# A change to a kernel

A Trainium2 kernel in raw Bass. Each change is traced through the code before it is run; then its result is given, and at the end why.

## The inputs

From the reference program:

~~~python
D_MODEL = 1024
BATCH = 1
SEQ = 512
DEPTH = 1
POOL_WINDOWS = (2, 4, 8, 16)
POOL_GROUPS = len(POOL_WINDOWS)
POOL_GROUP_DIM = D_MODEL // 16
POOL_WIDTH = POOL_GROUPS * POOL_GROUP_DIM
ATTN_PATTERNS = ((128, 1), (512, 4), (2048, 16))
N_ATTN_GROUPS = len(ATTN_PATTERNS)
HEAD_DIM = 64
HEADS_PER_GROUP = 4
N_ATTN_HEADS = N_ATTN_GROUPS * HEADS_PER_GROUP
ATTN_WIDTH = N_ATTN_HEADS * HEAD_DIM
ATTN_OUT_WIDTH = HEADS_PER_GROUP * HEAD_DIM
ROPE_THETA = 10000.0
BLOCK = 128
N_BRANCHES = 2
IN_WIDTH = POOL_WIDTH + 3 * ATTN_WIDTH + N_BRANCHES * D_MODEL
D_FF = ((8 * D_MODEL // 3 + 255) // 256) * 256
N_MOD = 9
EPS = 1e-6
DEPTH_2 = 2
N_MIXERS = 2
N_CONV_LAYERS = (DEPTH_2 + N_MIXERS - 1) // N_MIXERS
N_ATTN_LAYERS = DEPTH_2 // N_MIXERS
CONV_WIDTH = 3
N_HEADS = 16
KV_LATENT = 128
N_IDX_HEADS = 8
IDX_DIM = 64
TOPK_MAX = 256
Q_BLOCK = 128
ATTN_IN_WIDTH = N_HEADS * KV_LATENT + KV_LATENT + N_IDX_HEADS * IDX_DIM + IDX_DIM + N_IDX_HEADS
N_BUCKETS = 32
def setup_inputs(seed=0):
    out = dict(first_inputs(seed))
    for name, value in second_inputs(seed + 1).items():
        if name != "x":
            out[name + "_2"] = value
    return out
def setup_inputs(seed=0):
    import zlib
    import numpy as np
    out = dict(_drawn_inputs(seed))
    spreads = {}
    factors = {'g_norm_ffn1': 4.297,
     'g_norm_mix': 4.205,
     'pool_scale': 2.729,
     'g_norm_ffn2': 4.483,
     'kv_norm_g_2': 8.0,
     'kidx_ln_g_2': 8.0,
     'kidx_ln_b_2': 8.0,
     'router_bg_2': 6.78,
     'router_be_2': 8.0}
    for name, (base, spread) in spreads.items():
        noise = np.random.default_rng([zlib.crc32(name.encode()), seed]).standard_normal(out[name].shape)
        drawn = base * np.exp(spread * noise) if base else spread * noise
        out[name] = __import__('jax').numpy.asarray(drawn.astype(out[name].dtype))
    for name, factor in factors.items():
        out[name] = (out[name] * factor).astype(out[name].dtype)
    return out
~~~

## The kernel

This version passes the check below. Parts that the changes do not touch are left out, as marked.

~~~python
from contextlib import ExitStack
import numpy as np
import concourse.bass as bass
from concourse import mybir
F32 = mybir.dt.float32
I32 = mybir.dt.int32
U32 = mybir.dt.uint32
F32R = mybir.dt.float32r
ALU = mybir.AluOpType
ACT = mybir.ActivationFunctionType
AXX = mybir.AxisListType.X
P = 128
SEQ = 512
D = 1024
KT = D // P
# ... lines 16 to 43 left out
CHUNK = 2048
WBUF = 3
# ... lines 46 to 49 left out
MIX = 22
# ... lines 51 to 105 left out
        self.eng, self.sem, self.n = eng, sem, 0
    def did(self, ins):
        self.n += 1
        ins.then_inc(self.sem, 1)
    def wait(self):
        self.eng.wait_ge(self.sem, self.n)
def build(nc, A, out):
    with ExitStack() as ctx:
# ... lines 114 to 116 left out
        def sem(name):
            if name not in _sems:
                _sems[name] = ctx.enter_context(nc.semaphore(name))
            return _sems[name]
        H = sb("H", [P, KT, SEQ])
        HT = H[:].rearrange("p k s -> p (k s)").rearrange("p (t d) -> p t d", t=TT)
        with nc.sbuf_tensor("U", [P, KT, SEQ], F32) as U:
            pass
# ... lines 125 to 147 left out
        with nc.sbuf_tensor("arena", [P, 28544], F32) as arena, nc.sbuf_tensor("ring", [P, RING, CHUNK], F32) as ring:
            pass
        parts = sb("parts", [P, 28544], F32R)
        ring_low = sb("ring_low", [P, RING, CHUNK], F32R)
        bank = [ctx.enter_context(nc.psum_tensor(f"bank{i}", [P, 512], F32)) for i in range(8)]
        ident = keep[:, CC["ident"]:CC["ident"] + P]
        causal = keep[:, CC["causal"]:CC["causal"] + P]
        before = keep[:, CC["before"]:CC["before"] + P]
# ... lines 156 to 164 left out
                v = v.rearrange("p (a b) -> p a b", a=shape[0])
            if len(shape) == 3:
                v = v.rearrange("p (a b c) -> p a b c", a=shape[0], b=shape[1])
            return v
        def rounded(at, a, b):
            assert at + a * b <= 28544
            return parts[:, at:at + a * b].rearrange("p (a b) -> p a b", a=a)
        def col(name, i=0):
            return par[:, PC[name] + i:PC[name] + i + 1]
        spread = nc.dram_tensor("bias_spread", [P, HEADS2, 640], F32, kind="Internal").ap()
        scratch = nc.dram_tensor("bias_rows", [HEADS2, 640], F32, kind="Internal").ap()
        lnrows = nc.dram_tensor("ln_rows", [8, D], F32, kind="Internal").ap()
        xtok = area(0, TT, D)
        G = area(0, FT, SEQ)
        AC = area(11264, 2, 2, 256)
        UP = (rounded(12288, KT, SEQ), rounded(16384, KT, SEQ))
        UP_MIX = (rounded(4096, KT, SEQ), rounded(9728, KT, SEQ))
        WHI = rounded(20480, WBUF, CHUNK)
        UM = (ring_low[:, 4:6].rearrange("p r c -> p (r c)").rearrange("p (k s) -> p k s", k=KT),
              SEL[:].rearrange("p t d -> p (t d)").rearrange("p (k s) -> p k s", k=KT))
# ... lines 185 to 190 stand in the diff
        V = area(6144, 3, TT, 256)
        S1 = area(9216, 4, 768)
        PT1 = area(12288, 2, 768)
        PB = area(9216, 2, 528)
        PS2 = area(10272, 2, 528)
        PS4 = area(11328, 2, 528)
        PRC = area(12384, 2, SEQ)
        PD = area(13408, 2, SEQ)
        GT = area(14432, 16, SEQ)
        cosT = area(22624, SEQ)
        sinT = area(23136, SEQ)
        band = area(23648, CLASSES, SEQ)
        mod4 = area(25696, P)
        rotm = area(25824, P)
        wpool = area(25952, 2, P)
        YA = area(26208, 2, SEQ)
        YP = area(27232, 2, SEQ)
        RT = area(26208, 2, SEQ)
        RT2 = area(9216, SEQ)
        AC_MIX = area(27232, 2, 2, 256)
# ... lines 211 to 218 left out
        XTH = rounded(0, TT, D)
        XTL = rounded(8192, TT, D)
        SEL32 = SEL.bitcast(F32)
        FIRST = rounded(4096, TT, PAIRS)
# ... lines 223 to 226 left out
        SWT = [rounded(8704 + SEQ * g if g < 7 else 20992, 1, SEQ)[:, 0] for g in range(8)]
        YSH = (rounded(12288, 8, 512), rounded(0, 8, 512))
        YSL = (rounded(16384, 8, 512), rounded(21504, 8, 512))
        BEFORE = rounded(21504, 1, P)[:, 0]
        ONES = rounded(21632, 1, P)[:, 0]
# ... lines 232 to 237 left out
        EA = rounded(23600 + 1024, TT, 64)
        WH = rounded(25648, 2 * TT, 2)
# ... lines 240 to 255 left out
        MASK = rounded(18944, 3, SEQ)
        CAUSAL = rounded(25088, 1, P)
        IDENT = rounded(25216, 1, P)
# ... lines 259 to 292 left out
        def outs(stream, name, w, kts):
            first[name] = len(stream)
            n = 0
            for half in range(2):
                for k0 in range(0, kts, 4):
                    n += 1
                    nk = min(4, kts - k0)
# ... lines 300 to 322 left out
        for c, n in [(7, 4)] + [(c, 6 + 2 * c) for c in range(7)] + [(8, MIX), (9, MIX)]\
                + [(10 + g, MIX + 2 + 2 * g) for g in range(8)]:
# ... lines 325 to 332 left out
        outs(stream_a, "mix_out", A["w_out"], KT)
# ... lines 334 to 365 left out
        for which in "ab":
            for n, slot in enumerate(slots[which]):
                if which == "a" and n == first["branch"]:
                    held[0], held[1], held[4], held[5] = [("mix_tile", MIX + v) for v in (14, 16, 16, 16)]
# ... lines 370 to 376 left out
        splits, split_at = [], {}
        for name, which, ns in [
                ("ffn0", "a", [ffn_at(0, c) + w for c in range(FT // 2) for w in range(2)]),
                ("ffn0_out", "a", range(first["ffn0_out"], first["ffn0_out"] + 12)),
                ("mix", "a", [mix_at[c] for c in (0, 1, 2, 3, 4, 5, 6, 8, 9)]),
                ("gates", "a", [mix_at[10 + g] for g in range(8)]),
                ("mix_out", "a", range(first["mix_out"], first["mix_out"] + 4)),
                ("ffn1", "a", [ffn_at(1, c) + w for c in range(FT // 2) for w in range(2)]),
                ("ffn1_out", "a", range(first["ffn1_out"], first["ffn1_out"] + 12)),
                ("conv", "a", range(first["conv"], first["conv"] + 12)),
                ("conv_out", "a", range(first["conv_out"], first["conv_out"] + 4)),
                ("dsa_q", "b", range(3, 11)),
                ("dsa_out", "b", range(first["dsa_out"], first["dsa_out"] + 8))]:
            split_at[name] = len(splits)
            splits += [(which, n) for n in ns]
        tiles_at, n_ = {}, 0
        for name, m in (("ffn0", KT), ("ffn0_out", 2 * FT), ("mix", KT), ("mix_out", KT), ("ffn1", KT), ("ffn1_out", 2 * FT),
                        ("conv", KT), ("conv_out", KT), ("dsa_q", KT),
                        ("dsa_out", 2 * HEADS2)):
            tiles_at[name] = n_
            n_ += m
        def high(i):
            which, n = splits[i]
# ... lines 400 to 405 stand in the diff
                buf = ring_low[:, g % 2] if g else WHG[:, 0]
            if i >= split_at["dsa_out"]:
                buf = WHI[:, (i - split_at["dsa_out"]) % WBUF, 0:nk * cols]
            if 0 <= i - split_at["dsa_q"] < 8:
                buf = ring_low[:, 2 if (i - split_at["dsa_q"]) % 2 else 5]
            return buf, nk, cols
        def high_free(i):
# ... lines 413 to 418 stand in the diff
                return ("kv_mm", 2)
            which, n = splits[i - (2 if 0 <= g < 8 or 0 <= i - split_at["dsa_q"] < 8 else WBUF)]
            return streams[which][n][3:]
        def both(i):
            buf, nk, cols = high(i)
            which, n = splits[i]
            low = ring_low[:, slots[which][n], 0:nk * cols]
            return [v.rearrange("p (k n) -> p k n", k=nk) for v in (buf, low)]
        def wview(slot, nk, n):
            return ring[:, slot, 0:nk * n].rearrange("p (k n) -> p k n", k=nk)
        def chunk(which, n):
            _, nk, cols, _, _ = streams[which][n]
            return wview(slots[which][n], nk, cols)
        def landed(eng, which, n, more=0):
            eng.wait_ge(sem(f"w_{slots[which][n]}"), 16 * count[which][n] + more)
        ATT = dict(mm=16, s=16, max=16, e=16, ri=16, p=16, tp=8, pt=8, pv=16, y=8)
        OUTS = ("ffn0_out", "mix_out", "ffn1_out", "conv_out", "dsa_out")
        block = ctx.enter_context(nc.Block())
        def ends(eng):
            return [eng.value_load(plan[0:1, c:c + 1], min_val=EXPERTS - 2, max_val=MAX_ROUNDS * EXPERTS - 1)
# ... lines 439 to 506 left out
        def _(pool):
# ... lines 508 to 529 left out
            mixc = sem("mix_const")
# ... lines 531 to 544 left out
            pool.wait_ge(sem("mix_evac"), 6)
# ... lines 546 to 621 left out
        def _(act):
# ... lines 623 to 627 left out
                A_(dst, src, ACT.Copy).then_inc(sem(s), 1)
            act.wait_ge(sem("par"), 16)
            A_(csil[:], par[:, PC["c"]:PC["c"] + KT], ACT.Silu).then_inc(sem("csil"), 1)
            act.wait_ge(sem("x_in"), 16)
            for t in range(TT):
                st.did(A_(U[:, 2 * t:2 * t + 2], xtok[:, t].rearrange("p (a b) -> p a b", a=2), ACT.Square,
                          accum_out=small[:, 60 + t:61 + t]))
            for k in range(KT):
                act.wait_ge(sem("x_tp"), k + 1)
                evac(H[:, k], bank[k % 4][:], "x_h")
            def weights_high(i, j=None, more=0):
                which, n = splits[i]
                landed(act, which, n, more)
                if i >= WBUF and high_free(i):
                    s, v = high_free(i)
                    act.wait_ge(sem(s), v if j is None else j)
                buf, nk, cols = high(i)
                A_(buf, ring[:, slots[which][n], 0:nk * cols], ACT.Copy).then_inc(sem("w_high"), 1)
            def tile_high(dst, src):
                A_(dst, src, ACT.Copy).then_inc(sem("t_high"), 1)
# ... lines 648 to 654 stand in the diff
                            act.wait_ge(sem(name + "_used"), q - 1)
                        k0 = 4 * (q % (n // 2))
                        for k in range(k0, min(k0 + 4, kts)):
# ... lines 658 to 663 stand in the diff
                for k in tiles:
                    act.wait_ge(sem("h"), 8 * (i - 1) + k + 1)
                    A_(U[:, k], H[:, k], ACT.Square).then_inc(sem("squares"), 1)
            def norm(i, shift, split=False):
                if i == 0:
                    act.wait_ge(sem("pool_step"), 4)
                    st.wait()
                A_(small[:, 56:57], epsc[:, 0:1], ACT.Sqrt)
                if i:
                    squares(i, range(4, KT))
                    act.wait_ge(sem("sumsq"), i)
                A_(small[:, 48:52], bank[0][:, 0:4] if i else small[:, 60:64], ACT.Sqrt, scale=1.0 / D,
                   bias=epsc[:, 0:1]).then_inc(sem("root"), 1)
                if i == 0:
                    weights_high(0)
                    weights_high(1)
                if i == 1:
                    weights_high(split_at["mix"])
                for k in range(KT):
                    act.wait_ge(sem("normed"), 8 * i + k + 1)
# ... lines 684 to 693 left out
            def ffn(i):
# ... lines 695 to 699 left out
                weights_high(s0 + 2)
                for j in range(2):
                    tile(j, j)
                weights_high(s0 + 3)
                with act.Fori(0, 3) as it:
                    for r in range(3):
                        more = it * (16 if i else 32)
                        weights_high(s0 + 4 + 2 * r, it * 6 + (base + 2 * r + 2), more)
                        for s in range(2):
                            tile(it * 6 + (2 + 2 * r + s), s)
                        weights_high(s0 + 5 + 2 * r, it * 6 + (base + 2 * r + 4), more)
                weights_high(s0 + 22)
# ... lines 712 to 717 left out
                out_high(f"ffn{i}_out", FT, lambda k: G[:, k], UP, ready, 1 + 2 * i)
# ... lines 719 to 793 left out
            weights_high(split_at["mix"] + 1)
            weights_high(split_at["mix"] + 2)
            for m in range(MIX):
                act.wait_ge(sem("mix_tile"), m + 1)
                src = bank[m % 4][:]
                if m < 4:
                    evac(V[:, 0, m], src[:, 0:256], "mix_evac")
                elif m < 6:
                    evac(PB[:, m - 4, 16:528], src, "mix_evac")
                elif m < 12:
                    act.wait_ge(sem("tables"), 2)
                    evac(Q[:, m - 6], src, "mix_evac")
                elif m < 18:
                    evac(K[:, m - 12], src, "mix_evac")
                else:
                    evac(V[:, 1:3, m - 18], src.rearrange("p (g n) -> p g n", g=2), "mix_evac")
                if m % 2 and 5 <= m < 18:
                    weights_high(split_at["mix"] + (m + 1) // 2)
            weights_high(split_at["gates"] + 1)
# ... lines 813 to 815 left out
            def branch_gate(g):
                act.wait_ge(sem("mix_tile"), MIX + g + 1)
                A_(GT[:, g], bank[7][:], ACT.Sigmoid).then_inc(sem("mix_evac"), 1)
# ... lines 819 to 825 left out
                for s in range(2):
                    u = 2 * p + s
                    act.wait_ge(sem("att_ri"), u + 1)
                    A_(S1[:, u % 4], S1[:, u % 4], ACT.Copy, scale=small[:, 32 + u:33 + u]).then_inc(sem("att_p"), 1)
            def turned(p):
                act.wait_ge(sem("att_tp"), p + 1)
                act.wait_ge(sem("att_pv"), 2 * p)
                for s in range(2):
                    st.did(A_(PT1[:, s, 0:512], bank[4 + s][:], ACT.Copy))
                A_(PT1[:, :, 512:768], bank[6][:].rearrange("p (s n) -> p s n", s=2), ACT.Copy).then_inc(sem("att_pt"), 1)
            exponential(0)
            branch_gate(0)
            scaled(0)
            for p in range(1, 8):
                exponential(p)
                branch_gate(2 * p - 1)
                scaled(p)
                turned(p - 1)
                if p < 7:
                    weights_high(split_at["gates"] + p + 1)
# ... lines 846 to 853 stand in the diff
            ffn(1)
            for i in range(2):
                weights_high(split_at["conv"] + i)
            norm(3, lambda k: epsc[:, 2:3], True)
            weights_high(split_at["conv"] + 2)
            def conv_ready(k):
                act.wait_ge(sem("conv_bc"), k + 1)
                if k == 0:
                    act.wait_ge(sem("conv_b"), 8)
            def residual(g):
                act.wait_ge(sem("side_tp"), g + 2)
                evac(HT[:, g // 2, 512 * (g % 2):512 * (g % 2) + 512], bank[6 + g % 2][:], "side_out")
            for d in range(KT):
                act.wait_ge(sem("conv_c"), d + 1)
                if d >= 2:
                    act.wait_ge(sem("conv_u"), d - 1)
                evac(CG[:, d % 2], bank[3 * (d % 2)][:], "conv_cg")
                if d:
                    residual(d - 1)
                if d % 2:
                    for i in range(3 if d < 7 else 1):
                        weights_high(split_at["conv"] + 3 * (d // 2 + 1) + i)
            residual(7)
            out_high("conv_out", KT, lambda k: BC[:, k], UP, lambda k: conv_ready(k))
# ... lines 878 to 880 left out
            weights_high(split_at["dsa_q"])
# ... lines 882 to 886 left out
            weights_high(split_at["dsa_q"] + 1)
# ... lines 888 to 907 left out
            for h in range(2, HEADS2):
                if h % 2 == 0 and h < 14:
                    weights_high(split_at["dsa_q"] + h // 2 + 1)
                query(h)
            units = [(qb, h) for qb in range(TT) for h in range(HEADS2)]
            for i in range(len(units) + 3):
# ... lines 914 to 933 left out
                if i == 3 * HEADS2:
                    weights_high(split_at["dsa_out"])
            act.wait_ge(sem("att_tp"), ATT["tp"] + 64)
            out_high("dsa_out", HEADS2, lambda k: Q2[:, k], UP,
# ... lines 938 to 942 left out
        def _(dve):
            st = Steps(dve, sem("dve_step"))
            TSc, STT, TTn = nc.vector.tensor_scalar, nc.vector.scalar_tensor_tensor, nc.vector.tensor_tensor
# ... lines 946 to 950 left out
            def ada(n, a, r, more=0, buf=AC):
# ... lines 952 to 954 left out
                elif a >= 4:
                    dve.wait_ge(sem("ada_mm"), a - 3)
                w = chunk("a", n)
                for k in range(KT):
                    acc = buf[:, r % 2, k % 2]
# ... lines 960 to 967 left out
                TTn(buf[:, r % 2, 0], buf[:, r % 2, 0], buf[:, r % 2, 1], ALU.add).then_inc(sem("ada_step"), 1)
            def ada_mod(a, r, at=4):
# ... lines 970 to 974 left out
                TTn(dst, bank[at + r % 2][:, 0:2 * P:P], b, ALU.add).then_inc(sem("ada_mod"), 1)
            def modulated_gains(i):
                a = 24 * i
                g = PC[("g_ffn1", "g_mix", "g_ffn2")[i]]
                st.did(STT(out=gains[:, 8 * i:8 * i + 8], in0=mod[:, a + 8:a + 16], scalar=1.0,
                           in1=par[:, g:g + 8], op0=ALU.add, op1=ALU.mult))
            def modulated_gates(i):
                a = 24 * i
                st.did(TSc(gates[:, 8 * i:8 * i + 8], mod[:, a + 16:a + 24], (0.5, 1.0, 0.5)[i], None, ALU.mult))
            def weights_low(i, j=None):
                dve.wait_ge(sem("w_high"), (i if j is None else j) + 1)
                n = slots[splits[i][0]][splits[i][1]]
                buf, nk, cols = high(i)
                TTn(ring_low[:, n, 0:nk * cols], ring[:, n, 0:nk * cols], buf.bitcast(F32), ALU.subtract)\
                    .then_inc(sem("w_low"), 1)
            def tile_low(m, pair, at, src):
                dve.wait_ge(sem("t_high"), m + 1)
                TTn(pair[1][:, at], src, pair[0][:, at].bitcast(F32), ALU.subtract).then_inc(sem("t_low"), 1)
            def out_low(name, kts, rhs, pair, first_half, presum=None, idle=None, half_at=None):
                n = 2 * -(-kts // 4)
                m = tiles_at[name]
                for q in range(n):
                    if q == 2 and idle:
# ... lines 998 to 1006 stand in the diff
                                tile_low(m, pair, out_slot(name, q) + k - k0, rhs(k))
                            m += 1
                    if presum is not None and q == min(n // 2 + 2, n - 1):
                        dve.wait_ge(sem("squares"), 8 * presum - 4)
                        st.did(TTn(U[:, 0], U[:, 0], U[:, 1], ALU.add))
                        st.did(TTn(U[:, 2], U[:, 2], U[:, 3], ALU.add))
                        st.wait()
                        TTn(U[:, 0], U[:, 0], U[:, 2], ALU.add).then_inc(sem("presum"), 1)
            def roots(i):
                dve.wait_ge(sem("root"), i + 1)
                seq(nc.vector.reciprocal(small[:, 52:56], small[:, 48:52]))
                for t in range(TT):
                    TSc(diag[:, t], ident, small[:, 52 + t:53 + t], None, ALU.mult).then_inc(sem("diag"), 1)
            def norm(i, gain, parts_of=None, shift=None):
                if i:
                    roots(i)
                dve.wait_ge(sem("rstd"), i + 1)
                def rest(k):
                    dve.wait_ge(sem("t_high"), tiles_at[parts_of] + k + 1)
                    high_part = UP[0][:, k].bitcast(F32)
                    if shift is None:
                        i = TTn(UP[1][:, k], U[:, k], high_part, ALU.subtract)
# ... lines 1029 to 1039 left out
            def ffn(i):
                b, g, silu, base, s0 = sem("ffn_b"), sem("ffn_g"), sem("ffn_silu"), FT * i, split_at[f"ffn{i}"]
                def tile(j, r):
# ... lines 1043 to 1045 left out
                    TTn(dst, bank[2 * (r % 2) + 1][:], dst, ALU.mult).then_inc(g, 1)
# ... lines 1047 to 1053 left out
                def pair(c, it, s_next):
                    now = None if it is None else it * 6
                    n = 3 if c in (0, 10) else 2
                    for s in range(2):
                        if i == 0:
                            some_ada(c, it, range(1, n) if s else range(1))
                        if s_next[s] is not None:
                            weights_low(s_next[s], None if it is None else it * 6 + s_next[s])
# ... lines 1062 to 1127 left out
            def angles():
# ... lines 1129 to 1143 left out
                seq(TTn(k1, k1, turn, ALU.add))
# ... lines 1145 to 1158 left out
            weights_low(0)
            weights_low(1)
# ... lines 1161 to 1164 left out
            weights_low(split_at["mix"])
            for k in range(KT):
# ... lines 1167 to 1169 left out
                    dve.wait_ge(sem("mix_tile"), 4)
                tile_low(tiles_at["mix"] + k, UM, k, U[:, k])
            weights_low(split_at["mix"] + 1)
            dve.wait_ge(sem("tables"), 2)
            weights_low(split_at["mix"] + 2)
            for r in range(12):
                if r % 2 == 0:
                    weights_low(split_at["mix"] + (3, 4, 5, 6, 8, 9)[r // 2])
                    if r == 6:
                        weights_low(split_at["mix"] + 7)
                if r % 2 == 0 and r // 2 <= ADA_ALL - ADA_FFN:
                    a = ADA_FFN + r // 2
                    if a < ADA_ALL:
                        ada(ada_mix[a], a, a, buf=AC_MIX)
# ... lines 1184 to 1187 left out
                st.did(TTn(RT[:, 0], t, cosT, ALU.mult))
                st.did(TTn(RT[:, 1], bank[4 + r % 2][:], sinT, ALU.mult))
                st.wait()
                TTn(t, RT[:, 0], RT[:, 1], ALU.add).then_inc(sem("rope"), 1)
# ... lines 1192 to 1215 left out
                    dve.wait_ge(sem("att_s"), u + 1)
                    nc.vector.tensor_reduce(small[:, u:u + 1], S1[:, u % 4], AXX, ALU.max, negate=True)\
                        .then_inc(sem("att_max"), 1)
            def inverse(p):
                for s in range(2):
                    u = 2 * p + s
                    dve.wait_ge(sem("att_e"), u + 1)
                    nc.vector.reciprocal(small[:, 32 + u:33 + u], small[:, 16 + u:17 + u]).then_inc(sem("att_ri"), 1)
            def mixed(p):
                hp, c = p // CLASSES, p % CLASSES
                dve.wait_ge(sem("att_pv"), 2 * p + 2)
                nc.vector.tensor_copy(YA[:, hp, c:SEQ:CLASSES], bank[4][:, 0:P]).then_inc(sem("att_y"), 1)
            weights_low(split_at["gates"] + 1)
            for p in range(8):
                masked(p)
                inverse(p)
                if p:
                    mixed(p - 1)
                if 1 <= p < 7:
                    weights_low(split_at["gates"] + p + 1)
# ... lines 1236 to 1249 stand in the diff
            weights_low(split_at["ffn1"] + 1)
            norm(2, lambda k: gains[:, 16 + k:17 + k], "ffn1", lambda k: mod[:, 48 + k:49 + k])
            ffn(1)
            weights_low(split_at["conv"])
            gated_add("ffn1_out", 6, 16, 1)
            weights_low(split_at["conv"] + 1)
            norm(3, lambda k: col("g_final", k), "conv")
            weights_low(split_at["conv"] + 2)
            st.did(nc.vector.memset(CU[:, :, 0:2], 0.0))
            st.wait()
            for d in range(KT):
                b3 = 3 * (d % 2)
                cu, cv = CU[:, d % 2], CV[:, d % 2]
                dve.wait_ge(sem("conv_cg"), d + 1)
                dve.wait_ge(sem("conv_h"), d + 1)
                TTn(cu[:, 2:SEQ + 2], bank[b3 + 1][:], CG[:, d % 2], ALU.mult).then_inc(sem("conv_u"), 1)
                dve.wait_ge(sem("conv_u"), d + 1)
                seq(TSc(cv, cu[:, 0:SEQ], col("conv_k", d), None, ALU.mult))
                seq(STT(out=cv, in0=cu[:, 1:SEQ + 1], scalar=col("conv_k", 8 + d), in1=cv, op0=ALU.mult, op1=ALU.add))
                seq(STT(out=cv, in0=cu[:, 2:SEQ + 2], scalar=col("conv_k", 16 + d), in1=cv, op0=ALU.mult, op1=ALU.add))
                if d % 2:
                    for i in range(2 if d < 7 else 1):
                        weights_low(split_at["conv"] + 3 * (d // 2 + 1) + i)
                dve.wait_ge(sem("conv_b"), d + 1)
                TTn(BC[:, d], bank[b3 + 2][:], cv, ALU.mult).then_inc(sem("conv_bc"), 1)
                if d % 2 and d < 7:
                    weights_low(split_at["conv"] + 3 * (d // 2 + 1) + 2)
# ... lines 1277 to 1284 left out
            def moe(l):
# ... lines 1286 to 1302 left out
                def leading(values, top, hot):
                    seq(TTn(tie, values, over_8(top), ALU.is_equal))
                    seq(TTn(tie, tie, back4, ALU.mult))
                    seq(nc.vector.tensor_reduce(first_of, tie, AXX, ALU.max))
                    seq(TTn(hot, back4, over_8(first_of), ALU.is_equal))
# ... lines 1308 to 1311 left out
                seq(TTn(LG, bank[0][:, 0:4 * 72].rearrange("p (t n) -> p t n", t=TT),
# ... lines 1313 to 1317 left out
                seq(TTn(pairs(tmp), pairs(choice), over_e(oh), ALU.mult))
# ... lines 1319 to 1324 left out
                seq(TTn(oh12, oh1, oh2, ALU.add))
                TTn(pairs(EA), over_e(oh), over_g(oh12), ALU.mult).then_inc(sem("moe_ea"), 1)
                TTn(dif, best2, best1, ALU.subtract).then_inc(sem("moe_m"), 1)
                st.did(TTn(pairs(E0), over_e(oh), over_g(oh1), ALU.mult))
                st.did(TTn(pairs(E1), over_e(oh), over_g(oh2), ALU.mult))
# ... lines 1330 to 1333 left out
                seq(TTn(startf, cum, cnt, ALU.subtract))
                seq(TTn(RN, bank[5][:, 0:256].rearrange("p (t n) -> p t n", t=TT),
                        startf.unsqueeze(1).broadcast_to([P, TT, 64]), ALU.add))
                st.did(TTn(tmp, E0, RN, ALU.mult))
                seq(TTn(E1, E1, RN, ALU.mult))
# ... lines 1339 to 1364 left out
                seq(TTn(w1, w0, ex, ALU.mult))
                seq(TTn(w0, w0, w1, ALU.subtract))
# ... lines 1367 to 1369 left out
                for j, w in enumerate((w0, w1)):
                    TTn(WH[:, TT * j:TT * j + TT, 1], w, WH[:, TT * j:TT * j + TT, 0].bitcast(F32), ALU.subtract)\
# ... lines 1372 to 1384 left out
                def collect(e, s):
# ... lines 1386 to 1390 left out
                    TTn(w, bank[4 + s][:].rearrange("p (k n) -> p k n", k=KT), w, ALU.add)\
# ... lines 1392 to 1402 left out
                TTn(WSLOT[:, 16:24], WSLOT[:, 0:16:2], WSLOT[:, 1:16:2], ALU.add).then_inc(sem("moe_wslot"), 1)
# ... lines 1404 to 1433 left out
            weights_low(split_at["dsa_q"])
# ... lines 1435 to 1470 left out
            for t in range(TT):
                st.did(TTn(KI[:, t, 64:128], KI[:, t, 0:64], lnb[:], ALU.add))
# ... lines 1473 to 1475 left out
            for k in range(KT):
                tile_low(tiles_at["dsa_q"] + k, UQ, k, U[:, k])
            weights_low(split_at["dsa_q"] + 1)
            m = 0
            for qb in range(1, TT):
# ... lines 1481 to 1492 left out
                st.did(TTn(acc[:, n - P:n], acc[:, n - P:n], causal, ALU.add))
            st.wait()
            for r in range(TOPK // 8):
                if r in (0, 4, 7, 9, 12, 14):
                    weights_low(split_at["dsa_q"] + 2 + (0, 4, 7, 9, 12, 14).index(r))
# ... lines 1498 to 1513 left out
            for i in range(len(units) + 8):
                if i < len(units):
# ... lines 1516 to 1518 left out
                    dve.wait_ge(sem("att_mm"), ATT["mm"] + i + 1)
# ... lines 1520 to 1535 left out
                for g in given_at(i - 1):
# ... lines 1537 to 1540 left out
                    if g == 14:
                        for k in range(4):
                            tile_low(tiles_at["dsa_out"] + k, UP, out_slot("dsa_out", 0) + k, Q2[:, k])
                if i == 3 * HEADS2 + 2:
                    weights_low(split_at["dsa_out"])
# ... lines 1546 to 1550 left out
        def _(pe):
            mm, tp = nc.tensor.matmul, nc.tensor.transpose
            pe.wait_ge(sem("pool_step"), 1)
            def ada(a, r, at=4, buf=AC, half=None):
# ... lines 1555 to 1557 left out
                for j in range(2):
                    x = mm(bank[at + r % 2][:, P * j:P * j + P], buf[:, (r if half is None else half) % 2, 0, P * j:P * j + P],
                           ones[:], start=True, stop=True)
                x.then_inc(sem("ada_mm"), 1)
            def ada_columns(a):
# ... lines 1563 to 1565 left out
                w = chunk("a", a)
                for j in range(2):
                    for k in range(KT):
                        x = mm(bank[4 + a % 2][:, P * j:P * j + 1], w[:, k, P * j:P * j + P], csil[:, k:k + 1],
                               start=(k == 0), stop=(k == KT - 1))
                x.then_inc(sem("ada_mm"), 1)
            def sums(i, k, first_, ready, n):
                pe.wait_ge(sem(ready), n)
                for t in range(TT):
                    x = mm(bank[0][:, t:t + 1], U[:, k, P * t:P * t + P], ones[:, 0:1],
# ... lines 1576 to 1578 left out
            def rstd(i):
                for t in range(TT):
                    pe.wait_ge(sem("diag"), TT * i + t + 1)
                    x = mm(bank[6][:, P * t:P * t + P], ones[:], diag[:, t], start=True, stop=True)
# ... lines 1583 to 1603 left out
            def passes(o, w, cols, x, first_, last_):
                for n, (a, b) in enumerate(((w[0], x[0]), (w[0], x[1]), (w[1], x[0]))):
                    i = mm(o, a[:, cols[0], cols[1]], b,
                           start=first_ and n == 0, stop=last_ and n == 2)
                return i
            def ffn(i):
                a, b, g, base, s0 = sem("ffn_a"), sem("ffn_b"), sem("ffn_g"), FT * i, split_at[f"ffn{i}"]
                def pair(c, r, it):
                    for s in range(2):
# ... lines 1613 to 1616 left out
                        if it is None and r == s == 0:
                            for k in range(KT):
                                pe.wait_ge(sem("t_low"), tiles_at[f"ffn{i}"] + k + 1)
# ... lines 1620 to 1644 left out
            def outproj(name, kts, x, norm_no=None):
                i, t = split_at[name], tiles_at[name]
                n = -(-kts // 4)
                def product(half, c, k, d):
                    q = half * n + c
                    at = 4 * (q % 2) + k - 4 * c
                    return passes(bank[4 * half + d][:], both(i + q), (k - 4 * c, slice(P * d, P * d + P)),
                                  (x[0][:, at], x[1][:, at]), k == 0, k == kts - 1)
                for half in range(2):
                    for c in range(n):
                        tiles = range(4 * c, min(4 * c + 4, kts))
                        pe.wait_ge(sem("w_low"), i + half * n + c + 1)
                        if half == 0 or c < n - 1:
                            for k in tiles:
                                pe.wait_ge(sem("t_low"), t + k + (half * kts if kts > KT else 0) + 1)
# ... lines 1660 to 1665 left out
                        pe.wait_ge(sem("t_low"), t + kts + (kts if kts > KT else 0))
# ... lines 1667 to 1675 left out
            def token_output(name, kts, x, turn, logits):
                i, tl, n = split_at[name], tiles_at[name], kts // 4
                def product(half, c, k, t):
# ... lines 1679 to 1681 left out
                    for m, (a, b) in enumerate(((x[0], w[0]), (x[0], w[1]), (x[1], w[0]))):
                        last = mm(bank[4 * half + t][:], a[:, at, P * t:P * t + P], b[:, k - 4 * c, :],
                                  start=(k == m == 0), stop=(k == kts - 1 and m == 2))
                    return last
                def ready(half, c):
                    pe.wait_ge(sem("w_low"), i + half * n + c + 1)
                    pe.wait_ge(sem("t_low"), tl + 4 * c + 4 + (kts if half and kts > KT else 0))
# ... lines 1689 to 1720 left out
            def logits_of(l, t):
                pe.wait_ge(sem("u_low"), 8 * l + t + 1)
                pe.wait_ge(sem("u_high"), 8 * l + t + 1)
                for k in range(KT):
                    x = mm(bank[0][:, 72 * t:72 * t + 72], U[:, k, P * t:P * t + P], rw[:, l, k],
# ... lines 1726 to 1729 left out
            def rot(r):
                if r == 0:
                    pe.wait_ge(sem("mix_const"), 64)
                pe.wait_ge(sem("mix_evac"), r + 7)
# ... lines 1734 to 1736 left out
                mm(bank[4 + r % 2][:], rotm, src, start=True, stop=True).then_inc(sem("rot"), 1)
            landed(pe, "a", mix_at[7])
            w = chunk("a", mix_at[7])
            for k in range(KT):
                pe.wait_ge(sem("u"), k + 1)
                for t in range(TT):
                    x = mm(bank[t][:, 0:256], U[:, k, P * t:P * t + P], w[:, k, :], start=(k == 0), stop=(k == KT - 1))
                    if k == KT - 1:
                        x.then_inc(sem("mix_tile"), 1)
                if k < KT - 1:
                    x.then_inc(sem("v_mm"), 1)
            for m in range(4, MIX):
                pe.wait_ge(sem("mix_evac"), m - 3)
                if m < 18:
                    c, j = (m - 4) // 2, m % 2
                    pe.wait_ge(sem("w_low"), split_at["mix"] + c + 1)
                    for k in range(KT):
                        if m == 4:
                            pe.wait_ge(sem("t_low"), tiles_at["mix"] + k + 1)
                        x = passes(bank[m % 4][:], both(split_at["mix"] + c), (k, slice(P * j, P * j + P)),
                                   (UM[0][:, k], UM[1][:, k]), k == 0, k == KT - 1)
                else:
# ... lines 1759 to 1761 left out
                    for k in range(KT):
                        w = [v[:, at:at + 2, 256 * k:256 * k + 256] for v, at in ((WHM, 1), (ring_low, lo))]
                        for n, (a, b) in enumerate(((UM[0], w[0]), (UM[0], w[1]), (UM[1], w[0]))):
                            x = mm(bank[m % 4][:].rearrange("p (g n) -> p g n", g=2), a[:, k, t:SEQ:CLASSES], b,
                                   start=(k == n == 0), stop=(k == KT - 1 and n == 2))
                x.then_inc(sem("mix_tile"), 1)
# ... lines 1768 to 1773 left out
            for k in range(2):
                mm(bank[6 + k][:], wpool[:, k], PD[:, k], start=True, stop=True).then_inc(sem("yp_mm"), 1)
            def scores(p):
                hp, c = p // CLASSES, p % CLASSES
                pe.wait_ge(sem("att_s"), 2 * p)
                for g in range(3):
                    for s in range(2):
# ... lines 1781 to 1783 left out
                        x = mm(dst, Q[R, 2 * g + hp, c:SEQ:CLASSES], keys, start=True, stop=True)
                        if g == 2:
                            x.then_inc(sem("att_mm"), 1)
            def branch_gate(g):
                i = split_at["gates"] + g // 2
                pe.wait_ge(sem("w_low"), i + 1)
                pe.wait_ge(sem("mix_evac"), MIX + g)
# ... lines 1791 to 1793 left out
                x.then_inc(sem("mix_tile"), 1)
# ... lines 1795 to 1802 left out
            def values(p):
                hp, c = p // CLASSES, p % CLASSES
                pe.wait_ge(sem("att_pt"), p + 1)
                for j in range(6):
                    v = V[:, 0, j] if j < 4 else V[:, j - 3, c]
                    for s in range(2):
                        h = 2 * hp + s
                        x = mm(bank[4][64 * s:64 * s + 64, 0:P], v[:, 64 * h:64 * h + 64], PT1[:, s, P * j:P * j + P],
                               start=(j == 0), stop=(j == 5))
                        if j == 5:
                            x.then_inc(sem("att_pv"), 1)
            pe.wait_ge(sem("mix_evac"), MIX)
            pe.wait_ge(sem("rope"), 12)
            pe.wait_ge(sem("yp"), 2)
            scores(0)
            branch_gate(0)
            for p in range(1, 8):
                scores(p)
                branch_gate(2 * p - 1)
                turned(p - 1)
                branch_gate(2 * p)
                values(p - 1)
            turned(7)
            branch_gate(15)
            values(7)
            n = first["branch"]
            landed(pe, "a", n)
# ... lines 1830 to 1843 stand in the diff
            norm(3)
            def residual(g):
                pe.wait_ge(sem("normed"), 32)
                if g >= 2:
                    pe.wait_ge(sem("side_out"), g)
                for k in range(4):
                    x = tp(bank[6 + g % 2][:, P * k:P * k + P], U[:, 4 * (g % 2) + k, P * (g // 2):P * (g // 2) + P], ident)
                x.then_inc(sem("side_tp"), 1)
            for j in range(4):
                for s in range(2):
                    d = 2 * j + s
                    if d >= 2:
                        pe.wait_ge(sem("conv_bc"), d - 1)
                    names = ("conv_c", "conv_h", "conv_b")
                    if d == 0:
                        pe.wait_ge(sem("w_low"), split_at["conv"] + 2)
                        for k in range(KT):
                            pe.wait_ge(sem("t_low"), tiles_at["conv"] + k + 1)
                            for which in range(2):
                                x = passes(bank[which][:], both(split_at["conv"] + which), (k, slice(0, P)),
                                           (UP[0][:, k], UP[1][:, k]), k == 0, k == KT - 1)
# ... lines 1865 to 1879 left out
            def moe(l):
                pe.wait_ge(sem("moe_ge"), 7 * l + 2)
                pe.wait_ge(sem("moe_ea"), l + 1)
                for t in range(TT):
                    for j in range(t + 1):
                        mm(bank[5][:, 64 * t:64 * t + 64], BEFORE if j == t else ONES, EA[:, j],
                           start=(j == 0), stop=(j == t))
                for j in range(TT):
                    x = mm(bank[5][:, 256:320], ONES, EA[:, j], start=(j == 0), stop=(j == 3))
                x.then_inc(sem("moe_rank"), 1)
                def gather(c, k, t):
                    for j, part in enumerate((XTH, XTL)):
                        x = mm(bank[k][:], part[:, t, P * k:P * k + P], SEL[:, t, 512 * c:512 * c + 512],
# ... lines 1893 to 1907 left out
                for c in range(2):
                    for t in range(TT):
                        for j, picked in enumerate((FIRST, SEL)):
                            x = mm(bank[2 + c][0:2, :], WH[:, TT * j + t], picked[:, t, 512 * c:512 * c + 512],
# ... lines 1912 to 1916 left out
                def up(e, landed16, s):
# ... lines 1918 to 1920 left out
                    for k in range(KT):
                        for f in range(2):
                            c0 = D_EXP * k + f
                            x = mm(bank[s][64 * f:64 * f + 64, 0:2 * P].rearrange("p (w n) -> p w n", w=2),
# ... lines 1925 to 1930 left out
                def down(e, landed16, s):
# ... lines 1932 to 1935 left out
                    for d in range(KT):
                        for f in range(2):
                            for r in (0, 64):
                                x = mm(bank[4 + s][r:r + 64, WIN * d:WIN * d + WIN],
# ... lines 1940 to 1980 left out
                def tokens_back(half, t):
                    if half:
                        pe.wait_ge(sem("ht"), 8 * (1 + 2 * l) + t + 1)
                    for s in range(8):
                        for j, part in enumerate((YSH, YSL)):
                            x = mm(bank[4 + t][:], SWT[s][:, P * t:P * t + P], part[half][:, s],
# ... lines 1987 to 2007 left out
            mm(bank[6][0:HEADS2, :], RB[0:BUCKETS], BKT[0:BUCKETS, 0:512], start=True, stop=True)
            mm(bank[7][0:HEADS2, 0:P], RB[0:BUCKETS], BKT[0:BUCKETS, 512:640], start=True, stop=True)\
                .then_inc(sem("vb_mm"), 1)
            def qi(b, w, c0):
                for k in range(KT):
                    x = mm(bank[b][:], w[:, k, c0:c0 + P], U[:, k], start=(k == 0), stop=(k == KT - 1))
                return x
            landed(pe, "b", 0)
            w = chunk("b", 0)
            for t in range(TT):
                for k in range(KT):
                    x = mm(bank[4][:, P * t:P * t + P], U[:, k, P * t:P * t + P], w[:, k, 0:P],
# ... lines 2020 to 2023 left out
            qi(1, chunk("b", 1), 0).then_inc(sem("qi_mm"), 1)
            qi(2, chunk("b", 1), P).then_inc(sem("qi_mm"), 1)
            landed(pe, "b", 2)
            w = chunk("b", 2)
            qi(3, w, 0).then_inc(sem("qi_mm"), 1)
            for t in range(TT):
                for k in range(KT):
                    x = mm(bank[5][:, 72 * t:72 * t + 72], U[:, k, P * t:P * t + P], w[:, k, P:200],
# ... lines 2032 to 2037 left out
            for j in range(2):
                for k in range(KT):
                    pe.wait_ge(sem("t_high"), tiles_at["dsa_q"] + k + 1)
                    for n in range(2):
                        mm(query_bank(j)[:], w[n][:, k, P * j:P * j + P], UQ[0][:, k], start=(k == n == 0), stop=False)
            for j in range(2):
                for k in range(KT):
                    pe.wait_ge(sem("t_low"), tiles_at["dsa_q"] + k + 1)
                    x = mm(query_bank(j)[:], w[0][:, k, P * j:P * j + P], UQ[1][:, k], start=False, stop=(k == KT - 1))
# ... lines 2047 to 2059 left out
            for qb in range(1, TT):
                for h in range(IDX_HEADS):
# ... lines 2062 to 2067 left out
                    mm(bank[m % 4][:, 0:n], QI[R, h // 2, P * qb:P * qb + P], KIT[R, 0:n], start=True, stop=True)\
# ... lines 2069 to 2080 left out
            def logits(u):
# ... lines 2082 to 2085 left out
                mm(bank[u % 2][:, 0:n], Q2[:, h, qb * P:qb * P + P], CKVT[:, 0:n], start=True, stop=False)
                mm(bank[u % 2][:, 0:n], IDENT[:, 0], MASK[:, qb - 1, 0:n] if qb else CAUSAL[:, 0], start=False, stop=True)\
# ... lines 2088 to 2096 left out
            for i in range(len(units) + 7):
# ... lines 2098 to 2108 left out
                if i >= 7 and g < 16 and j <= units[4 * g][0]:
# ... lines 2110 to 2115 left out
                    x = mm(bank[4 + g % 2][:], CKV[:, j], PT4[:, g % 2, j], start=(j == 0), stop=(j == qb))
# ... lines 2117 to 2151 left out
~~~

## The check

Each version is built for the chip and then run in the instruction-level simulator with its race detector on. The run must end, and the outputs must be finite and agree with the reference within bounds. A version can fail by a data race, a semaphore race, a deadlock, NaN or inf, wrong values, a read of memory that it has not written, or a refusal by the build. The simulator fills memory that was never written with NaN and refuses most reads of bytes that still belong to an earlier tile.

## Change 1, to the kernel above

~~~diff
--- before.py
+++ after.py
@@ -185,6 +185,7 @@
         UQ = (ring_low[:, 0:2].rearrange("p r c -> p (r c)").rearrange("p (k s) -> p k s", k=KT), UM[1])
         WHM = rounded(14432, 3, CHUNK)
         WHG = rounded(20576, 1, CHUNK)
+        WHO = rounded(22624, 1, CHUNK)
         Q = area(0, 6, SEQ)
         K = area(3072, 6, SEQ)
         MG = area(0, KT, SEQ)
@@ -400,6 +401,10 @@
             _, nk, cols, _, _ = streams[which][n]
             buf = WHI[:, i % WBUF, 0:nk * cols]
             m, g = i - split_at["mix"], i - split_at["gates"]
+            if i == split_at["mix_out"]:
+                buf = WHO[:, 0]
+            if i == split_at["mix_out"] + 1:
+                buf = WHI[:, 0]
             if 0 <= m < 9:
                 buf = WHM[:, m % 3]
             if 0 <= g < 8:
@@ -413,6 +418,9 @@
             g = i - split_at["gates"]
             if 0 <= g < 3:
                 return ("mix_tile", MIX) if g else None
+            q = i - split_at["mix_out"]
+            if 0 <= q < 4:
+                return (("merged", 1), ("merged", KT), ("mix_out_used", 1), ("mix_out_used", 2))[q]
             if 0 <= i - split_at["mix"] < 3 or i == split_at["dsa_q"]:
                 return None
             if i == split_at["dsa_q"] + 1:
@@ -648,7 +656,9 @@
             def out_high(name, kts, rhs, dst, ready, norm_no=None):
                 n = 2 * -(-kts // 4)
                 for q in range(n):
-                    if q or name == "mix_out":
+                    if name == "mix_out" and q == 1:
+                        pass
+                    elif q or name == "mix_out":
                         weights_high(split_at[name] + q)
                     if kts > KT or q < n // 2:
                         if kts > KT and q >= 2:
@@ -658,6 +668,8 @@
                             if q < n // 2:
                                 ready(k)
                             tile_high(dst[0][:, out_slot(name, q) + k - k0], rhs(k))
+                    if name == "mix_out" and q == 1:
+                        weights_high(split_at[name] + q)
                     if q == n // 2 + 1 and norm_no is not None:
                         squares(norm_no, range(4))
             def squares(i, tiles):
@@ -846,8 +858,7 @@
                 branch_gate(2 * p)
             turned(7)
             branch_gate(15)
-            act.wait_ge(sem("merged"), 8)
-            out_high("mix_out", KT, lambda k: MG[:, k], UP_MIX, lambda k: None, 2)
+            out_high("mix_out", KT, lambda k: MG[:, k], UP_MIX, lambda k: act.wait_ge(sem("merged"), k + 1), 2)
             weights_high(split_at["ffn1"])
             weights_high(split_at["ffn1"] + 1)
             norm(2, lambda k: mod[:, 48 + k:49 + k], True)
@@ -998,9 +1009,9 @@
                         idle()
                     if q == (half_at or n // 2 + 1):
                         first_half()
-                    if q or name == "mix_out":
+                    if q:
                         weights_low(split_at[name] + q)
-                    if kts > KT or q < n // 2:
+                    if name != "mix_out" and (kts > KT or q < n // 2):
                         k0 = 4 * (q % (n // 2))
                         for k in range(k0, min(k0 + 4, kts)):
                             if q or name != "dsa_out":
@@ -1236,14 +1247,20 @@
             mixed(7)
             dve.wait_ge(sem("att_y"), 8)
             dve.wait_ge(sem("mix_evac"), MIX + 16)
+            dve.wait_ge(sem("mix_const"), 64)
             for d in range(KT):
+                if d:
+                    dve.wait_ge(sem("merged"), d)
                 dve.wait_ge(sem("merge_ab"), d + 1)
-                st.did(TTn(MG[:, d], bank[(2 * d) % 4][:], GT[:, d], ALU.mult))
-                st.did(TTn(RT2[:], bank[(2 * d + 1) % 4][:], GT[:, 8 + d], ALU.mult))
+                st.did(TTn(MG[:, d], bank[4 + (2 * d) % 4][:], GT[:, d], ALU.mult))
+                st.did(TTn(RT2[:], bank[4 + (2 * d + 1) % 4][:], GT[:, 8 + d], ALU.mult))
                 st.wait()
                 TTn(MG[:, d], MG[:, d], RT2[:], ALU.add).then_inc(sem("merged"), 1)
-                dve.wait_ge(sem("merged"), d + 1)
-            dve.wait_ge(sem("mix_const"), 64)
+                if d == 1:
+                    weights_low(split_at["mix_out"])
+                if d:
+                    tile_low(tiles_at["mix_out"] + d - 1, UP_MIX, d - 1, MG[:, d - 1])
+            tile_low(tiles_at["mix_out"] + KT - 1, UP_MIX, KT - 1, MG[:, KT - 1])
             out_low("mix_out", KT, lambda k: MG[:, k], UP_MIX, lambda: gated_add("mix_out", 2, 8, 0), 2)
             weights_low(split_at["ffn1"])
             gated_add("mix_out", 2, 8, 1)
@@ -1830,14 +1847,15 @@
             landed(pe, "a", n + 1)
             pe.wait_ge(sem("att_y"), 8)
             for d in range(KT):
+                if d == 1:
+                    pe.wait_ge(sem("mix_evac"), MIX + 16)
                 if d >= 2:
                     pe.wait_ge(sem("merged"), d - 1)
                 for b, y in enumerate((YP, YA)):
                     for k in range(2):
-                        x = mm(bank[(2 * d + b) % 4][:], chunk("a", n + b)[:, k, P * d:P * d + P], y[:, k],
+                        x = mm(bank[4 + (2 * d + b) % 4][:], chunk("a", n + b)[:, k, P * d:P * d + P], y[:, k],
                                start=(k == 0), stop=(k == 1))
                 x.then_inc(sem("merge_ab"), 1)
-            pe.wait_ge(sem("merged"), 8)
             outproj("mix_out", KT, UP_MIX, 2)
             norm(2)
             ffn(1)
~~~

### Trace

1. The diff in order.
 - `WHO = rounded(22624, 1, CHUNK)`: new view, words 22624–24672 of `parts`.
 - `high`: mix_out chunk 0 moves to `WHO`, chunk 1 to `WHI[:, 0]`.
 - `high_free`: mix_out chunks 0–3 get the waits merged 1, merged 8, mix_out_used 1 and mix_out_used 2.
 - `out_high`: for mix_out, chunk 1's weights move after tiles 4–7.
 - ACT: `merged` 8 becomes `merged` k+1 per tile.
 - `out_low`: drops mix_out's chunk-0 weights and all its tiles.
 - DVE merge loop: reads banks 4–7, interleaves `weights_low` and `tile_low`, and moves the mix_const wait ahead of the loop.
 - PE: merge writes banks 4–7, adds mix_evac MIX+16 at d = 1, drops merged 8 before `outproj`.

2. Index base. ffn0 has 22 entries, ffn0_out 12, mix 9, gates 8, so `split_at["mix_out"]` = 51. For i = 51, m = 17−9 = 8+9 = 17 and g = 8, so neither later branch overrides the new buffers (g < 8 fails). Chunk 53 gives 53 % 3 = 2, `WHI` slot 2, words 24576–26624. Chunk 54 gives slot 0, words 20480–22528. Width: nk = 4 and half of D = 512 columns, 2048 words, equal to CHUNK. The end, 24672, is below 28544.

3. The sum for m in step 2 was garbled: mix begins at 34, so m = 51−34 = 17. The conclusion stands.

4. Who owns `WHO`'s bytes? The `with` over `arena` and `ring`, whose body is `pass`, releases both before `parts` and `ring_low` of the same sizes are allocated, so the low views share bytes with the plain ones, and `parts` likewise lies over `arena`. Words 22624–24672 are `cosT`, `sinT` and the first half of `band`; `GT` ends at exactly 14432 + 16·512 = 22624. ACT writes `WHO` only after merged ≥ 1. DVE raises that after rope, all eight `masked` calls and mixed(7), and PE's attention reads finished before att_pv 16, which mixed(7) waits on. The `mix_const` wait also now precedes the first merge, so those loads are ordered too. Closed.

5. `WHI[:, 0]`, words 20480–22528, covers part of `GT[:, 11]` through most of `GT[:, 15]`. `GT[:, 8 + d]` is still read at d = 7. Chunk 1 waits `("merged", KT)`, after the last read. `WHG` shares the place but was gate weight 0, consumed long before by PE.

6. Does chunk 2 trample `WHO`? Slot 2 begins at 24576, so 96 words overlap. The wait is mix_out_used 1. The increment is in left-out lines, but the printed `act.wait_ge(sem(name + "_used"), q - 1)` before refilling tile slots shows that the count is of consumed chunks. Count 1 is then chunk 0. `YA` also overlaps from 26208; merged 8 was already waited on by ACT at tile 7, and it follows merge_ab 8. Chunk 3 reuses slot 0 after count 2, i.e. chunk 1. ffn1's 55 in slot 1 takes its wait from splits[52], the entry of chunk 1, later than chunk 0's use of `WHO`. Orders agree.

7. Could early tiles hit live attention data? `UP_MIX[0]` is 4096–8192 over `K` and `V`; `UP_MIX[1]` is 9728–13824 over `S1`, `PT1` and old `PD`. `MG` is 0–4096 and `RT2` 9216–9728, both disjoint from the pair. Tile 0 needs merged 1, which transitively needs att_pv 16, so all PE reads of K, V and PT1 are over. No live reader remains.

8. PSUM banks. d = 0 writes 4 and 5: bank 4's last reader is mixed(7), closed by att_y 8; bank 5's is ACT in `turned(7)`, ahead of att_pt on ACT's strict FIFO, and PE waited for att_pt 8 in values(7). d = 1 writes 6 and 7: bank 6's read is the att_pt instruction itself; bank 7's is the sigmoid of gate 15, closed by the new mix_evac MIX+16. d = 2 writes 4 and 5 after merged 1; d = 7 writes 6 and 7 after merged 6, i.e. d = 5's reads. Each reuse has its wait.

9. With PE's merged 8 gone, can `outproj` reach bank data too soon? Half 0 writes banks 0–3, whose attention readers finished before att_y 8. It reads tiles only under w_low and t_low. Half 1 writes banks 4–7, needing w_low of chunk 2, which DVE raises after tile_low 7, hence after merged 8 and the last merge reads. The Trainium skill's PSUM page says two engines on one bank and quadrant at once is an error; here no such overlap is left.

10. Counts. ACT's `w_high` order stays 51, 52, 53, 54. DVE's `w_low` order is 51 at d = 1, then q = 1, 2, 3 through `if q:`. `t_low` gets tiles 0–6 in the loop and 7 after it; `out_low` adds none. Positions d−1 match `at = 4 * (q % 2) + k - 4 * c`, which equals k. `out_slot` is left out, but ACT used it for the same pair before. Other names call `out_low` with `if q:`, as before.

11. Can the interleave lock? At d = 1 DVE has raised merged 2, then wants w_high 52; ACT needs merged 1 and the DMA. Tile_low(0) needs t_high, needing merged 1. At d = 4 tile_low(3) needs merged 4, raised at d = 3. At d = 5 tile_low(4) needs ACT's q = 1 tiles, which precede chunk 1's weights, so merged 8 does not block them. At d = 7 tile_low(6) needs merged 7. Tile_low(7) needs merged 8, already issued. Meanwhile PE at d needs merged d−1 only. The DMA for chunk 0 is the one hidden dependency: slots are left out, but the printed `held` frees are mix_tile MIX+14 and MIX+16, reached before the merge; nothing printed ties it to merge_ab 8.

12. DVE's same-engine hazards. `dve.wait_ge(sem("merged"), d)` at the top protects `RT2` rewriting and MG[d−1] before tile_low. Tile 7 reads MG[7] after t_high, which ACT raised after merged 8. `st.wait()` still guards the add. The Vector page's warning about unsynchronised read-after-write is met.

13. Forecast: a pass. The riskiest new access is ACT's write of `WHO` over the tables and `band` while merging continues; `("merged", 1)` with DVE's earlier waits closes it. The residual doubt is the left-out ring slot order for mix_out chunk 0 and the exact place of the mix_out_used increments.

Verdict before the run: it passes the check (chance of passing: 85 in 100).

### Result

The version passed the check. It also gave the right result on a Trainium2 chip.

## Why change 1 passed

A near version failed with a data race:

~~~text
PsumBankConflict: PSUM bank conflict (core 0): PE WRITE(bank7) and the earlier Activation READ(bank7) both use PSUM bank 7, partitions 0-31, and nothing orders them: the earlier instruction is Activation instruction #267 and engine PE is only synchronized with Activation instructions through #266.
Prior Instruction I-1618 : ACT Activation wait:S[mix_tile]>=38 out=[dt.float32@arena_set+22112:[[28544, 128], [1, 512]]] in=[dt.float32@bank7_set:[[512, 128], [1, 512]], 0, 1, 0] func=ActivationFunctionType.Sigmoid  update:S[mix_evac]++1
[cut]
~~~

From that version to this one:

~~~diff
--- before.py
+++ after.py
@@ -1848,4 +1848,6 @@
             pe.wait_ge(sem("att_y"), 8)
             for d in range(KT):
+                if d == 1:
+                    pe.wait_ge(sem("mix_evac"), MIX + 16)
                 if d >= 2:
                     pe.wait_ge(sem("merged"), d - 1)
~~~

In the merge loop PE writes `bank[4 + (2 * d + b) % 4]`: banks 4 and 5 at d = 0, 6 and 7 at d = 1. Bank 7 is most exposed, because ACT's last sigmoid, `A_(GT[:, g], bank[7][:], ACT.Sigmoid)` with g = 15, reads it after `turned(7)`. PE's own `branch_gate(15)` waits only for `MIX + 15` = 37, and `att_pt` 8 comes from an ACT instruction before that sigmoid.

The line that holds is `pe.wait_ge(sem("mix_evac"), MIX + 16)` at d == 1: 22 + 16 = 38, the increment which gate 15's sigmoid itself makes.

The near version lacks just these two lines. Its message names ACT instruction #267 waiting `S[mix_tile]>=38`, writing `arena_set+22112` = 14432 + 15·512, so `GT[:, 15]`, with PE synchronized through #266 only. #266 is likely the `att_pt` copy.

Before the change the merge used banks 0–3, and after gate 15 PE next wrote bank 7 in `outproj`'s second half, after `merged` 8; DVE waits for `mix_evac` 38 before merging.

The deciding rule, from the Trainium skill's PSUM page and the message, is that two engines on the same bank and quadrant must be ordered. That page says the chip raises an error, not a stall. The near version on a chip: not run.

The trace in hindsight. Step 8 decided it: "bank 7's is the sigmoid of gate 15, closed by the new mix_evac MIX+16" is exactly what the near run confirms.

Step 11 is false in "PE at d needs merged d−1 only": at d = 1 it needs `mix_evac` 38 and no `merged`, and at d = 0 neither. ACT reaches gate 15 before waiting on any `merged`, so its conclusion of no lock stands. Step 2's "m = 17−9 = 8+9 = 17" is wrong arithmetic; 51 − 34 = 17, as step 3 restates.

Steps 6, 10 and 11 rested partly on left-out lines: the place of the `mix_out_used` increments, `out_slot`, and the ring slot order. The pass in the simulator and on the chip shows no failure from these; their exact text stays unseen.

To carry over. When PE's output moves to other PSUM banks, find each new bank's last reader on another engine and check that PE's waits cover that very read, not just the one before it.
